# A change to a kernel

A Trainium2 kernel in Tile for eight cores. Each change is traced through the code before it is run; then its result is given, and at the end why.

## The inputs

From the reference program:

~~~python
D_MODEL = 1024
BATCH = 1
SEQ = 512
DEPTH = 2
DIFF_HEADS = 4
DIFF_HD = 64
DIFF_W = DIFF_HEADS * 2 * DIFF_HD
MLA_HEADS = 8
MLA_NOPE = 64
MLA_ROPE = 32
MLA_V = 64
MLA_QK = MLA_NOPE + MLA_ROPE
Q_LORA = 256
KV_LORA = 128
MLA_W = MLA_HEADS * MLA_V
ROPE_THETA = 10000.0
CONV_W = 512
CONV_K = 3
N_BRANCH = 3
PEER_HEADS = 8
N_KEYS = 128
N_EXPERTS = N_KEYS * N_KEYS
PEER_DQ = 256
PEER_DK = PEER_DQ // 2
K_SUB = 16
PEER_TOPK = 16
PEER_CHUNK = 128
PLE_DIM = 256
BLOCK_Q = 128
NORM_EPS = 1e-6
NEG_INF = -1e30
IN_SPLITS = (DIFF_W, DIFF_W, DIFF_W, Q_LORA, KV_LORA, MLA_ROPE, CONV_W, CONV_W, CONV_W, N_BRANCH * D_MODEL)
D_IN = 3 * DIFF_W + Q_LORA + KV_LORA + MLA_ROPE + 3 * CONV_W + N_BRANCH * D_MODEL
kernel_name = "hybrid_diffattn_mla_shortconv_peer"
~~~

The reference program's inputs, by name, type and shape, before any split over the cores:

~~~text
x: bfloat16 [1, 512, 1024]
p: bfloat16 [2, 1, 512, 256]
g_mix: bfloat16 [2, 1024]
w_in: bfloat16 [2, 1024, 6560]
g_diff_q: bfloat16 [2, 64]
g_diff_k: bfloat16 [2, 64]
lam_q1: bfloat16 [2, 64]
lam_k1: bfloat16 [2, 64]
lam_q2: bfloat16 [2, 64]
lam_k2: bfloat16 [2, 64]
g_diff_sub: bfloat16 [2, 128]
g_cq: bfloat16 [2, 256]
w_uq: bfloat16 [2, 256, 768]
g_ckv: bfloat16 [2, 128]
w_ukv: bfloat16 [2, 128, 1024]
g_mla_q: bfloat16 [2, 96]
g_mla_k: bfloat16 [2, 96]
conv_w: bfloat16 [2, 3, 512]
w_br_diff: bfloat16 [2, 512, 1024]
w_br_mla: bfloat16 [2, 512, 1024]
w_br_conv: bfloat16 [2, 512, 1024]
w_out: bfloat16 [2, 1024, 1024]
g_ffn: bfloat16 [2, 1024]
w_query: bfloat16 [2, 1024, 2048]
sub_keys: bfloat16 [2, 2, 8, 128, 128]
u_experts: bfloat16 [2, 16384, 1024]
v_experts: bfloat16 [2, 16384, 1024]
g_ple: bfloat16 [2, 1024]
w_ple_gate: bfloat16 [2, 1024, 1024]
w_ple_proj: bfloat16 [2, 256, 1024]
~~~

## The kernel

This version passes the check below. Parts that the changes do not touch are left out, as marked.

~~~python
import math
import numpy as np
import ml_dtypes
import concourse.bass as bass
from concourse import mybir
F32 = mybir.dt.float32
BF = mybir.dt.bfloat16
FH = mybir.dt.float16
I32 = mybir.dt.int32
AF = mybir.ActivationFunctionType
ALU = mybir.AluOpType
AX = mybir.AxisListType
# ... lines 13 to 17 left out
def input_shard_spec():
    m = CORES
    return {
# ... lines 21 to 23 left out
        "conv_w": (None, None, m),
# ... lines 25 to 32 left out
def _tables():
    t = {}
    t["ident"] = _bf(np.eye(128))
# ... lines 36 to 69 left out
    ob = np.zeros((128, 128), np.float32)
    ob[0:64, 0:64] = 1.0 / 64; ob[64:, 64:] = 1.0 / 64
    t["oblk"] = _bf(ob)
    sm = np.zeros((8, 3, 128), np.float32)
    sm[:, 0] = 1.0 / 1024
    sm[0:4, 1] = 1.0 / 256
    sm[4:6, 2] = 1.0 / 128
    t["sm8"] = sm
    t["iota7"] = np.broadcast_to(np.arange(128, dtype=np.int32)[None, :], (128, 128)).copy()
    t["iobf"] = _bf(np.broadcast_to(np.arange(128, dtype=np.float32)[None, :], (128, 128)))
    sm16 = np.zeros((128, 3, 128), np.float32)
    sm16[0:8] = t["sm8"]
    p = {}
    p["cb1"] = np.concatenate([t["ident"], _bf(sm16.reshape(128, 384))], axis=1)
    p["cb2"] = np.concatenate([t[k] for k in CB2], axis=1)
    p["cbias"] = t["bias"]
    p["cf"] = np.ascontiguousarray(np.concatenate([t["cs"], t["iota7"].view(np.float32)], axis=1))
    s8 = np.zeros((8, 128, 8), np.float32)
    s8[:, 0:64] = t["sel8"]
    p["csel"] = np.ascontiguousarray(np.concatenate([t["sel"], s8], axis=2))
    return p
def kernel(tc, ins, outs):
    nc = tc.nc
    V, S, P, T = nc.vector, nc.scalar, nc.gpsimd, nc.tensor
    TB = _tables()
    dr = {k: nc.inline_tensor(v, name="tb_" + k) for k, v in TB.items()}
    pid = nc.sync.partition_id()
    hid = nc.sync.snap(pid // 2) if False else pid // 2
    MM = T.matmul
    NB = [6, 5, 3]
    UB = 5
    ms_cm = tc.manual_schedule(engines={mybir.EngineType.PE, mybir.EngineType.SP}); ms_cm.__enter__()
    cp_cm = tc.sbuf_pool(name="cp", bufs=1); cp = cp_cm.__enter__()
    wp_cm = tc.sbuf_pool(name="wp", bufs=1); wp = wp_cm.__enter__()
    hp_cm = tc.sbuf_pool(name="hp", bufs=1); hp = hp_cm.__enter__()
    pp_cm = tc.psum_pool(name="pp", bufs=6); pp = pp_cm.__enter__()
    pt_cm = tc.psum_pool(name="pt", bufs=2); pt = pt_cm.__enter__()
    dq = nc.sync
    def ps(shape=(128, 512), dt=F32):
        return pp.tile(list(shape), dt, name="mm", tag="mm")
    def pst(shape=(128, 1024), dt=BF):
        return pt.tile(list(shape), dt, name="tr", tag="tr")
    def cload(key, shape, dt=BF, src=None):
        tl = cp.tile(shape, dt, name="c_" + key)
        dq.dma_start(out=tl[:], in_=src if src is not None else dr[key][:])
        return tl
    cb1 = cload("cb1", [128, 512])
    ident = cb1[:, 0:128]
    sm8 = cb1[0:8, 128:512].rearrange("p (a n) -> p a n", a=3)
    xin = wp.tile([128, 4, 128], BF, name="xin", tag="pin", bufs=1)
    dq.dma_start(out=xin[:], in_=ins["x"][0].rearrange("(a p) d -> p a d", p=128))
    gv = cp.tile([128, 3, 2], BF, name="gv")
    for i, k in enumerate(("g_mix", "g_ffn", "g_ple")):
        dq.dma_start(out=gv[:, i, :], in_=ins[k].rearrange("l p -> p l"), allow_slow_non_contiguous=True)
    gvf = cp.tile([128, 3, 2], F32, name="gvf")
    V.tensor_copy(gvf[:], gv[:])
    ones = cp.tile([128, 128], BF, name="ones")
    V.memset(ones[:], 1.0)
    eps = cp.tile([128, 1], F32, name="eps")
    V.memset(eps[:], 1e-6)
    eps96 = cp.tile([128, 1], F32, name="eps96")
# ... lines 131 to 144 stand in the diff
        wa = wp.tile([128, 8, 256], BF, name="wa")
        wqkv = wp.tile([128, 8, 3, 128], BF, name="wqkv")
        offs = (1536, 2976, 1952, 2464)
        for j in (0, 1):
            dq.dma_start(out=wa[:, :, j * 64:(j + 1) * 64], in_=win[:, :, bass.ds(pid * 64 + offs[j], 64)])
        w["wa"], w["wqkv"] = wa, wqkv
        def rest():
            for j in range(3):
                dq.dma_start(out=wqkv[:, :, j, :], in_=win[:, :, bass.ds(hid * 128 + j * 512, 128)])
            for j in (2, 3):
                dq.dma_start(out=wa[:, :, j * 64:(j + 1) * 64], in_=win[:, :, bass.ds(pid * 64 + offs[j], 64)])
        w["rest"] = rest
        return w
    def load_b0(l, w):
        wu = wp.tile([128, 4, 128], BF, name="wu")
        wkn = wp.tile([128, 2, 128], BF, name="wkn")
        wvv = wp.tile([128, 2, 64], BF, name="wvv")
        P.memset(wkn[:, :, 64:128], 0.0)
        uq = ins["w_uq"][l].rearrange("(r p) m -> p r m", p=64)
        ukv = ins["w_ukv"][l].rearrange("(r p) m -> p r m", p=64)
        for o in (0, 64):
            dq.dma_start(out=wkn[o:o + 64, :, 0:64], in_=ukv[:, :, 0:64])
            dq.dma_start(out=wu[o:o + 64, :, 0:96], in_=uq)
            dq.dma_start(out=wvv[o:o + 64, :, :], in_=ukv[:, :, 64:128])
        P.tensor_copy(wu[:, :, 96:112], wu[:, :, 80:96])
        P.tensor_copy(wu[:, :, 112:128], wu[:, :, 64:80])
        w["wu"], w["wkn"], w["wvv"] = wu, wkn, wvv
    def load_b(l, w):
        win = ins["w_in"][l].rearrange("(k p) c -> p k c", p=128)
        wg = wp.tile([128, 8, 3, 128], BF, name="wg")
        for b in range(3):
            dq.dma_start(out=wg[:, :, b, :], in_=win[:, :, bass.ds(pid * 128 + 3488 + b * 1024, 128)])
        w["wg"] = wg
    def load_c(l, w):
        wbd = wp.tile([128, 4, 128], BF, name="wbd")
        dq.dma_start(out=wbd[:], in_=ins["w_br_diff"][l].rearrange("(h p) d -> p h d", p=128))
        wbm = wp.tile([128, 4, 128], BF, name="wbm")
        dq.dma_start(out=wbm[:], in_=ins["w_br_mla"][l].rearrange("(p j) d -> p j d", j=4))
        wbc = wp.tile([128, 4, 128], BF, name="wbc")
        dq.dma_start(out=wbc[:], in_=ins["w_br_conv"][l].rearrange("(p j) d -> p j d", j=4))
        w["wbd"], w["wbm"], w["wbc"] = wbd, wbm, wbc
        wo = wp.tile([128, 8, 128], BF, name="wo")
        dq.dma_start(out=wo[:], in_=ins["w_out"][l].rearrange("(k p) d -> p k d", p=128))
        w["wo"] = wo
        wqy = wp.tile([128, 8, 256], BF, name="wqy")
        dq.dma_start(out=wqy[:], in_=ins["w_query"][l].rearrange("(k p) d -> p k d", p=128))
        w["wqy"] = wqy
        sk = wp.tile([128, 2, 128], BF, name="sk")
        dq.dma_start(out=sk[:], in_=ins["sub_keys"][l, :, 0].rearrange("a n d -> n a d"))
        w["sk"] = sk
    def load_ple(l, w):
        wpr = wp.tile([128, 2, 128], BF, name="wpr")
        dq.dma_start(out=wpr[:], in_=ins["w_ple_proj"][l].rearrange("(k p) d -> p k d", p=128))
        pin = wp.tile([128, 4, 256], BF, name="pin", tag="pin", bufs=1)
        dq.dma_start(out=pin[:], in_=ins["p"][l, 0].rearrange("(a p) f -> p a f", p=128))
        wpg = wp.tile([128, 8, 128], BF, name="wpg", tag="wpg", bufs=1)
        dq.dma_start(out=wpg[:], in_=ins["w_ple_gate"][l].rearrange("(k p) d -> p k d", p=128))
        w["wpg"], w["wpr"], w["pin"] = wpg, wpr, pin
# ... lines 203 to 228 stand in the diff
            P.tensor_tensor(lp[:, a], lqv[:, a, 0], lqv[:, a, 1], op=ALU.mult)
        ls = cp.tile([128, 2, 2], F32, name="ls")
        V.tensor_reduce(ls[:], lp[:], axis=AX.X, op=ALU.add)
        le = cp.tile([128, 2, 2], F32, name="le")
        S.activation(le[:], ls[:], AF.Exp)
        P.tensor_tensor(nlama[:], le[:, 1], le[:, 0], op=ALU.subtract)
        for l in range(2):
            P.tensor_scalar(nlama[:, l:l + 1], nlama[:, l:l + 1], -LI[l], None, op0=ALU.add)
    def load_gc():
        gc = cp.tile([64, 2, 8], BF, name="gc")
        P.memset(gc[:], 1.0)
        for l in range(2):
            dq.dma_start(out=gc[:, l, 0:4], in_=ins["g_cq"][l].rearrange("(r p) -> p r", p=64), allow_slow_non_contiguous=True)
            dq.dma_start(out=gc[:, l, 4:6], in_=ins["g_ckv"][l].rearrange("(r p) -> p r", p=64), allow_slow_non_contiguous=True)
        gcs = cp.tile([64, 2, 8], F32, name="gcs")
        P.tensor_tensor(gcs[:], gc[:], sel8.unsqueeze(1).to_broadcast([64, 2, 8]), op=ALU.mult)
        gcc = cp.tile([64, 2], F32, name="gcc")
        V.tensor_reduce(gcc[:], gcs[:], axis=AX.X, op=ALU.add)
        return gcc
    def warm(n):
        pw_ = pt.tile([128, 512], F32, name="tr", tag="tr")
        for _ in range(n):
            MM(pw_[:], lhsT=ident, rhs=cb1[:], start=True, stop=True)
    def sumsend(ap, sq, np_, nm):
        p1 = ps()
        MM(p1[0:1, :], lhsT=ones[0:np_, 0:1], rhs=sq[:], start=True, stop=True)
        ss = ap.tile([1, 2, 512], BF, name="ss_" + nm, tag="ss", bufs=1)
        S.activation(ss[:, 0], p1[0:1, :], AF.Copy)
        V.tensor_tensor(ss[:, 1], p1[0:1, :], ss[:, 0], op=ALU.subtract)
        return ss
    def summed(lhs, s8, np_):
        p2 = ps()
        for h in range(2):
            MM(p2[0:np_, :], lhsT=lhs, rhs=s8[:, h, :], start=(h == 0), stop=(h == 1))
        return p2
    def gather_norm(ap, l, which, nm, tr=False, dst=None, mid=lambda: warm(9)):
        xg = ap.tile([128, 512], FH, name="xg_" + nm, tag="b5", bufs=NB[0])
        V.tensor_scalar(xg[:], x32[:], gvf[:, which, l:l + 1], None, op0=ALU.mult)
        sq = ap.tile([128, 512], BF, name="sq_" + nm, tag="b5", bufs=NB[0])
        S.activation(sq[:], x32[:], AF.Square)
        if nm == "b":
            warm(3)
        ss = sumsend(ap, sq, 128, nm)
        XG = dst if dst is not None else hp.tile([128, 8, 512], FH, name="H")
        s8 = hp.tile([8, 2, 512], BF, name="s8a")
        with tc.collective(replica_groups=GRP, shared_outs=[XG[:], s8[:]], sems=2) as cc:
            i0 = cc.remote_dma_broadcast_einops(XG[:], xg[:], remote_sem=cc.sems[0], repeat="R p t -> S p R t")
            i1 = cc.remote_dma_broadcast_einops(s8[:], ss[:], remote_sem=cc.sems[1], repeat="R p h t -> S (R p) h t")
            cc.wait_inc(cc.sems[0], i0, acquire=[XG[:]])
            cc.wait_inc(cc.sems[1], i1, acquire=[s8[:]])
        mid()
        rb = rstd(ap, summed(sm8[:, 0, :], s8, 128)[:], 128, nm)
        if tr:
            return XG, rb, rstd_t(ap, s8, sm8[:, 0, 0:1], nm)
        return XG, rb
    def rstd(ap, p, np_, nm, cols=512, out=None, e=1e-6):
        ln = ap.tile([128, cols], F32, name="rl_" + nm, tag="f5", bufs=NB[1])
        S.activation(ln[0:np_, :], p, AF.Ln, bias=(eps if e == 1e-6 else eps96)[0:np_, :])
        r = out if out is not None else ap.tile([128, cols], F32, name="rr_" + nm, tag="r5", bufs=NB[2])
        S.activation(r[0:np_, :], ln[0:np_, :], AF.Exp, scale=-0.5)
        return r
    def rstd_t(ap, s8, col, nm):
        pt4 = ps()
        for a in range(4):
            for h in range(2):
                MM(pt4[:, a:a + 1], lhsT=s8[:, h, a * 128:(a + 1) * 128], rhs=col, start=(h == 0), stop=(h == 1))
        rt = ap.tile([128, 4], F32, name="rt_" + nm)
        S.activation(rt[:], pt4[:, 0:4], AF.Ln, bias=eps[:])
        S.activation(rt[:], rt[:], AF.Exp, scale=-0.5)
        return rt
    ust, VEs = {}, {}
    def u_load(l, e):
        if e < 16:
            ust[l, e] = wp.tile([128, 1024], BF, name="ust", bufs=UB)
            dq.dma_start(out=ust[l, e][:], in_=ins["u_experts"][l, e * 128:(e + 1) * 128, :])
    def v_load(l, e):
        if e == 0:
            VEs[l] = cp.tile([128, 16, 1024], BF, name="VE")
        dq.dma_start(out=VEs[l][:, e, :], in_=ins["v_experts"][l, e * 128:(e + 1) * 128, :])
    utp = {}
    def ut_pe(l, e):
        utp[e] = pst((128, 8, 128))
        for k in range(8):
            T.transpose(utp[e][:, k, :], ust[l, e][:, k * 128:(k + 1) * 128], ident)
        u_load(l, e + UB)
        if l == 0 and e == 0:
            load_ple(l, ws[l])
    def ut_ev(l, e, act=None):
        if act is False or (act is None and e % 2 == 0):
            V.tensor_copy(UT[:, :, e * 128:(e + 1) * 128], utp[e][:])
        else:
            S.activation(UT[:, :, e * 128:(e + 1) * 128], utp[e][:], AF.Copy)
    def ut_tiles(l, a, b):
        for e in range(a, b):
            ut_pe(l, e)
            ut_ev(l, e)
    w = load_a(0)
    ws = {0: w}
    p0 = pst()
    for a in range(4):
        T.transpose(p0[:, a * 128:(a + 1) * 128], xin[:, a, :], ident)
    V.tensor_copy(x32[:], p0[:, 0:512])
    csel = cload("csel", [128, 10], F32, src=dr["csel"][bass.ds(pid, 1)].rearrange("o p f -> (o p) f"))
    sel, sel8 = csel[:, 0:2], csel[0:64, 2:10]
    gcc = load_gc()
# ... lines 334 to 339 stand in the diff
    cs = cf[:, 0:512]
    iota7 = cf[:, 512:640].bitcast(I32)
    load_g3()
    load_b(0, w)
    lq = load_lq()
    load_c(0, w)
    TC = 4
    iob = cp.tile([128, 128, TC], BF, name="iob")
    P.tensor_copy(iob[:], iobf.unsqueeze(2).to_broadcast([128, 128, TC]))
    ekey = cp.tile([128, 200], I32, name="ekey")
    P.memset(ekey[:], 0)
    UT = cp.tile([128, 8, 2048], BF, name="UT")
    for e in range(UB):
        u_load(0, e)
    for l in range(2):
        gf, nlam = gfa[:, l, :], nlama[:, l:l + 1]
        with tc.sbuf_pool(name="pa%d" % l, bufs=1, reuse_waits="tile") as ap:
            NB[:] = [4, 8, 3]
            f5 = lambda nm, np_=128, cols=512: ap.tile([np_, cols], F32, name=nm, tag="f5", bufs=NB[1])
# ... lines 359 to 365 stand in the diff
                Hn = HA[:].rearrange("p h k (r t) -> p k r h t", r=8)
                s8n = S8A[:].rearrange("c h x (r t) -> c x r h t", r=8)
                Hk = lambda k: Hn[:, k]
                pv = lambda p: p[:].rearrange("p (r h t) -> p r h t", r=8, h=2)
                p2 = ps()
                for h in range(2):
                    MM(pv(p2), lhsT=sm8[:, 0, :], rhs=s8n[:, h], start=(h == 0), stop=(h == 1))
                r = rstd(ap, p2[:], 128, "a")
            wa, wqkv = w["wa"], w["wqkv"]
            msa = tc.manual_schedule(engines={mybir.EngineType.DVE, mybir.EngineType.Activation, mybir.EngineType.Pool}); msa.__enter__()
            def proj(lhs):
                p = ps()
                for k in range(8):
                    MM(pv(p), lhsT=lhs(k), rhs=Hk(k), start=(k == 0), stop=(k == 7))
                return p
            X = {}
            def p_A(): X["A"] = proj(lambda k: wa[:, k, 0:128])
            def p_B(lo=0, hi=8):
                if lo == 0:
                    X["B"] = ps()
                for k in range(lo, hi):
                    MM(pv(X["B"]), lhsT=wa[:, k, 128:256], rhs=Hk(k), start=(k == 0), stop=(k == 7))
            def p_q(): X["q"] = proj(lambda k: wqkv[:, k, 0, :])
            def p_k(): X["k"] = proj(lambda k: wqkv[:, k, 1, :])
            def p_v(): X["v"] = proj(lambda k: wqkv[:, k, 2, :])
            def d_vr():
                X["vt"] = c5("vt")
                V.tensor_tensor(X["vt"][:], X["v"][:], r[:], op=ALU.mult)
            def p_vt():
                X["vT"] = ps((128, 4, 128))
                for a in range(4):
                    MM(X["vT"][:, a, :], lhsT=X["vt"][:, a * 128:(a + 1) * 128], rhs=ident, start=True, stop=True)
            cu = f5("cu", 64)
            csq = c5("csq", 64, dt=BF)
            cT = c5("cT")
            g1 = gcc[:, l:l + 1]
            CT = ap.tile([128, 8, 512], FH, name="CT", tag="XG", bufs=1)
            cs8 = hp.tile([8, 2, 512], BF, name="s8a")
            def c_chain():
                V.tensor_tensor(cu[:], X["A"][0:64, :], r[0:64, :], op=ALU.mult)
                S.activation(csq[:], cu[:], AF.Square)
                V.tensor_scalar(cT[0:64, :], cu[:], g1, None, op0=ALU.mult)
                V.scalar_tensor_tensor(cT[64:128, :], cu[:], g1, cT[0:64, :], op0=ALU.mult, op1=ALU.subtract)
            def c_send():
                css = sumsend(ap, csq, 64, "c")
                with tc.collective(replica_groups=GRP, shared_outs=[CT[:], cs8[:]], sems=2) as cc:
                    i0 = cc.remote_dma_broadcast_einops(CT[:], cT[:], remote_sem=cc.sems[0], repeat="R p t -> S p R t")
                    i1 = cc.remote_dma_broadcast_einops(cs8[:], css[:], remote_sem=cc.sems[1], repeat="R p h t -> S (R p) h t")
                    cc.wait_inc(cc.sems[0], i0, acquire=[CT[:]])
                    cc.wait_inc(cc.sems[1], i1, acquire=[cs8[:]])
            cx = ap.tile([128, 512], F32, name="cx")
            kn = ap.tile([128, 512], FH, name="kn")
            vd = ap.tile([128, 4, 128], FH, name="vd")
            def d_cx():
                V.tensor_tensor(cx[64:128, :], X["A"][64:128, :], r[64:128, :], op=ALU.mult)
                P.tensor_tensor(cx[64:128, :], cx[64:128, :], r[64:128, :], op=ALU.mult)
            def d_q():
                qr = f5("qr")
                V.tensor_tensor(qr[:], X["q"][:], r[:], op=ALU.mult)
                pqv = qr[:].rearrange("p (b s t) -> p b s t", b=2, s=2)
                t1 = ap.tile([128, 2, 128], F32, name="t1", tag="f5", bufs=NB[1])
                V.tensor_scalar(t1[:], pqv[:, :, 0, :], sel[:, 0:1], None, op0=ALU.mult)
# ... lines 428 to 433 left out
            def p_n():
                qsq = X["qsq"]
                X["pn"] = ps()
# ... lines 437 to 443 left out
            def p_n2():
                ksq = X["ksq"]
                X["pn2"] = ps()
# ... lines 447 to 456 left out
            def d_v():
                S.activation(vd[:], X["vT"][:], AF.Copy)
# ... lines 459 to 462 left out
            def conv_u():
                P.memset(u[64:128, 0:2], 0.0)
                V.tensor_tensor(u[64:128, 2:514], X["B"][64:128, :], cx[64:128, :], op=ALU.mult)
            def conv_b():
                X["cbs"] = f5("cbs")
                V.tensor_tensor(X["cbs"][64:128, :], X["B"][0:64, :], r[0:64, :], op=ALU.mult)
            def conv_y():
                X["ys"] = ys = [f5("y%d" % i) for i in range(3)]
                for i in range(3):
                    P.tensor_scalar(ys[i][64:128, :], u[64:128, i:i + 512], cw[64:128, i:i + 1], None, op0=ALU.mult)
            def conv_p():
                ys = X["ys"]
                P.tensor_tensor(ys[0][64:128, :], ys[0][64:128, :], ys[1][64:128, :], op=ALU.add)
                P.tensor_tensor(ys[0][64:128, :], ys[0][64:128, :], ys[2][64:128, :], op=ALU.add)
                P.tensor_tensor(yc[64:128, :], ys[0][64:128, :], X["cbs"][64:128, :], op=ALU.mult)
# ... lines 478 to 485 left out
            def m_rk():
                P.memset(RK[64:128, :], 1.0)
                rstd(ap, summed(sm8[:, 2, 0:64], cs8, 64)[0:64, :], 64, "ckv", out=RK)
            def p_mk():
                X["mk"] = ps()
# ... lines 491 to 493 left out
            def p_mq():
                X["mq"] = ps()
                for c in range(4):
                    MM(X["mq"][:], lhsT=w["wu"][:, c, :], rhs=CT[:, c, :], start=(c == 0), stop=(c == 3))
            def p_mv():
                X["mv"] = ps((128, 4, 64))
# ... lines 500 to 508 left out
            def p_z():
                zzk = X["zzk"]
                X["pz"] = ps()
                MM(X["pz"][0:96, :], lhsT=o96[:, 0:96], rhs=zzk[:], start=True, stop=True)
# ... lines 513 to 520 left out
            def p_zq():
                zzq = X["zzq"]
                X["pzq"] = ps()
                for a in range(4):
                    MM(X["pzq"][:, a:a + 1], lhsT=zzq[:, a * 128:(a + 1) * 128], rhs=o96[:, 0:1], start=True, stop=True)
# ... lines 526 to 529 left out
            def m_rc():
                X["rc"] = rstd_t(ap, cs8, sm8[:, 1, 0:1], "cq")
            def m_rv():
                X["rv"] = rstd_t(ap, cs8, sm8[:, 2, 0:1], "cv")
            def m_k1():
                rrk = rstd(ap, X["pz"][0:96, :], 96, "mk", e=96e-6)
                kq = X["kq"] = f5("kq", 96)
                V.tensor_tensor(kq[:], X["kg"][0:96, :], rrk[0:96, :], op=ALU.mult)
            def m_k2():
                kq = X["kq"]
                S.activation(kh[:, 0, :], kq[:], AF.Copy)
                V.tensor_tensor(kh[:, 1, :], kq[:], kh[:, 0, :], op=ALU.subtract)
            def m_q():
                S.activation(qh[:, 0, :], X["qg"][0:96, :], AF.Copy)
                P.tensor_tensor(qh[:, 1, :], X["qg"][0:96, :], qh[:, 0, :], op=ALU.subtract)
            def m_fq():
                V.tensor_tensor(fq[:], X["pzq"][:, 0:4], X["rc"][:], op=ALU.mult)
                V.tensor_tensor(fq[:], fq[:], X["rc"][:], op=ALU.mult)
                S.activation(fq[:], fq[:], AF.Ln, bias=eps96[:])
                S.activation(fq[:], fq[:], AF.Exp, scale=-0.5)
            def m_f2():
                V.tensor_tensor(fq[:], fq[:], X["rc"][:], op=ALU.mult)
            def m_v():
                V.tensor_tensor(vm[:], X["mv"][:], X["rv"][:].unsqueeze(2).to_broadcast([128, 4, 64]), op=ALU.mult)
# ... lines 554 to 561 left out
            at = ap.tile([128, 6, 128], FH, name="at")
            def d_s(m):
                r0, r1 = 64 * m, 64 * m + 64
                p, ph = [pt.tile([128, 512], F32, name="tr", tag="tr") for _ in range(2)]
                MM(p[:, 0:256], lhsT=ident, rhs=bias[:, 0:256], start=True, stop=False)
                MM(p[:, 0:256], lhsT=X["qn"][r0:r1, 0:128], rhs=kn[r0:r1, 0:256], start=False, stop=True)
                MM(ph[:], lhsT=ident, rhs=bias[:, 256:768], start=True, stop=False)
                MM(ph[:], lhsT=X["qn"][r0:r1, 128:256], rhs=kn[r0:r1, :], start=False, stop=True)
                X["d", m] = (p, ph)
            def d_m(m):
                p, ph = X["d", m]
                V.tensor_reduce(nm[:, m:m + 1], p[:, 0:256], axis=AX.X, op=ALU.max, negate=True)
                V.tensor_scalar(nms[:, m:m + 1], nm[:, m:m + 1], sc, None, op0=ALU.mult)
                V.tensor_reduce(nm[:, 2 + m:3 + m], ph[:], axis=AX.X, op=ALU.max, negate=True)
                V.tensor_scalar(nms[:, 2 + m:3 + m], nm[:, 2 + m:3 + m], sc, None, op0=ALU.mult)
            def d_e(m):
                p, ph = X["d", m]
                S.activation(el[:, m, :], p[:, 0:256], AF.Exp, bias=nms[:, m:m + 1], scale=sc, accum_out=zs[:, m:m + 1])
                S.activation(eh[:, m, :], ph[:], AF.Exp, bias=nms[:, 2 + m:3 + m], scale=sc, accum_out=zs[:, 2 + m:3 + m])
            def d_dg():
# ... lines 582 to 584 left out
                for i in range(4):
                    if i % 2:
                        S.activation(dg[:, i, :], ident, AF.Copy, scale=rz[:, i:i + 1])
                    else:
                        V.tensor_scalar(dg[:, i, :], ident, rz[:, i:i + 1], None, op0=ALU.mult)
            def d_p():
                X["pa"], X["pb"] = ps((128, 4, 128)), ps((128, 4, 128))
# ... lines 592 to 597 left out
            def d_at():
                V.tensor_copy(at[:, 0:2, :], X["pa"][:, 0:2, :])
                S.activation(at[:, 2:6, :], X["pb"][:], AF.Copy)
            YD = ap.tile([128, 2, 8, 128], FH, name="YD")
            def d_o():
                po = X["po"] = ps()
# ... lines 604 to 609 left out
            def d_on():
                X["pon"] = ps()
# ... lines 612 to 628 left out
            def m_s(b):
                pm = X["m", b] = ps()
# ... lines 631 to 633 left out
                MM(pm[:, n - 128:n], lhsT=ident, rhs=mdiag, start=False, stop=True)
            def m_e(b):
# ... lines 636 to 638 left out
                S.activation(em[:, b, 0:n], pm[:, 0:n], AF.Exp, bias=mn2[:, b:b + 1], scale=fq[:, b:b + 1], accum_out=mzs[:, b:b + 1])
            def m_z(b):
                V.reciprocal(mrz[:, b:b + 1], mzs[:, b:b + 1])
                V.tensor_scalar(mdg[:, b, :], ident, mrz[:, b:b + 1], None, op0=ALU.mult)
            def m_t():
                pT = X["pT"] = [ps((128, 4, 128)) for _ in range(3)]
# ... lines 645 to 648 left out
            def m_mt():
                pT = X["pT"]
                S.activation(mt[:, 7:10, :], pT[2][:, 0:3, :], AF.Copy)
                V.tensor_copy(mt[:, 4:7, :], pT[1][:, 0:3, :])
                S.activation(mt[:, 0:4, :], pT[0][:], AF.Copy)
            YM = X["YM"] = ap.tile([128, 4, 512], FH, name="YM", tag="E4", bufs=1)
            def m_o():
                pmo = ps()
                for n_, (kb, o, nb) in enumerate(((0, 0, 4), (1, 4, 3), (2, 7, 2), (3, 9, 1))):
                    MM(pmo[0:64, kb * 128:512], lhsT=vm[:, kb, :], rhs=mt[:, o:o + nb, :], start=(n_ == 0), stop=(n_ == 3))
                ym = c5("ym", 64)
                V.tensor_copy(ym[:], pmo[0:64, :])
                X["cc"] = tc.collective(replica_groups=GRP, shared_outs=[YM[:], YD[:]], sems=2)
                cc = X["ccv"] = X["cc"].__enter__()
                X["im"] = cc.remote_dma_broadcast_einops(YM[:], ym[:], remote_sem=cc.sems[0], repeat="R (i j) t -> S (R i) j t", sizes={"j": 4})
            gs = ap.tile([128, 3, 512], FH, name="gs")
            def g_p(b): X["g", b] = proj(lambda k: w["wg"][:, k, b, :])
            def g_v(b):
                ge = X["ge", b] = f5("ge%d" % b)
                V.tensor_tensor(ge[:], X["g", b][:], r[:], op=ALU.mult)
                (P if b == 1 else V).tensor_scalar(ge[:], ge[:], -80.0, None, op0=ALU.max)
            def g_s(b):
                ge = X["ge", b]
                S.activation(ge[:], ge[:], AF.Exp, scale=-1.0)
                S.activation(ge[:], ge[:], AF.Ln, bias=1.0)
            def g_s2(b):
                S.activation(gs[:, b, :], X["ge", b][:], AF.Exp, scale=-1.0)
            def br_m():
                p = ps()
                for j in range(4):
                    MM(p[:], lhsT=w["wbm"][:, j, :], rhs=YM[:, j, :], start=(j == 0), stop=(j == 3))
                X["m1"] = f5("m1")
                V.tensor_tensor(X["m1"][:], gs[:, 1, :], p[:], op=ALU.mult)
            def br_d():
                YDv = YD[:].rearrange("p b (h s) t -> p h b s t", s=2)
                p = ps()
                for h in range(4):
                    MM(p[:], lhsT=w["wbd"][:, h, :], rhs=YDv[:, h], start=(h == 0), stop=(h == 3))
                X["m0"] = f5("m0")
                V.tensor_tensor(X["m0"][:], gs[:, 0, :], p[:], op=ALU.mult)
            def br_c():
                p = ps()
                for j in range(4):
                    MM(p[:], lhsT=w["wbc"][:, j, :], rhs=YC[:, j, :], start=(j == 0), stop=(j == 3))
                X["m2"] = f5("m2")
                V.tensor_tensor(X["m2"][:], gs[:, 2, :], p[:], op=ALU.mult)
            def br_cm():
                P.tensor_tensor(X["m2"][:], X["m2"][:], X["m1"][:], op=ALU.add)
            MX = ap.tile([128, 2, 8, 256], FH, name="MX", tag="XG", bufs=1)
            def br_send():
                mx = b5("mx", dt=FH)
                with tc.collective(replica_groups=GRP, shared_outs=[MX[:, h] for h in range(2)], sems=2) as cc:
                    wt = []
                    for h in range(2):
                        hs = slice(h * 256, h * 256 + 256)
                        V.tensor_tensor(mx[:, hs], X["m0"][:, hs], X["m2"][:, hs], op=ALU.add)
                        wt.append(cc.remote_dma_broadcast_einops(MX[:, h], mx[:, hs], remote_sem=cc.sems[h], repeat="R p t -> S p R t"))
                    for h in range(2):
                        cc.wait_inc(cc.sems[h], wt[h], acquire=[MX[:, h]])
                hold = ap.tile([1, 2], FH, name="holdA")
                dq.dma_start(out=hold[:], in_=mx[0:1, 510:512])
            def up(*es):
                for e in es:
                    ut_pe(l, e)
            def ue(e, act=None):
                ut_ev(l, e, act)
            n0 = 9 * l
            p_A(); p_q(); c_chain(); c_send(); d_cx(); p_k(); d_q(); p_v(); d_k()
# ... lines 717 to 723 stand in the diff
            br_send(); up(n0); ue(n0, False); up(n0 + 1); ue(n0 + 1, True)
            for e in range(n0 + 2, n0 + 5):
                up(e); ue(e)
            warm(3)
            xg = hp.tile([128, 512], FH, name="xgb")
            sq = hp.tile([128, 512], BF, name="sqb")
            for h in range(2):
                pw = ps()
                hs = slice(h * 256, h * 256 + 256)
                for k in range(8):
                    MM(pw[:, 0:256], lhsT=w["wo"][:, k, :], rhs=MX[:, h, k, :], start=(k == 0), stop=(k == 7))
                V.tensor_tensor(x32[:, hs], x32[:, hs], pw[:, 0:256], op=ALU.add)
                V.tensor_scalar(xg[:, hs], x32[:, hs], gvf[:, 1, l:l + 1], None, op0=ALU.mult)
                S.activation(sq[:, hs], x32[:, hs], AF.Square)
            msa.__exit__(None, None, None)
        skT = wp.tile([128, 2, 128], BF, name="skT")
        prj = hp.tile([128, 512], BF, name="prj", tag="prj", bufs=1)
        def fill_b():
            ptr = pst((128, 8, 128))
            for a in range(2):
                T.transpose(ptr[:, a, :], w["sk"][:, a, :], ident)
            V.tensor_copy(skT[:], ptr[:, 0:2, :])
            ptr = pst((128, 8, 128))
            for a in range(4):
                for f in range(2):
                    T.transpose(ptr[:, f * 4 + a, :], w["pin"][:, a, f * 128:(f + 1) * 128], ident)
            warm(3)
            pTt = ap.tile([128, 2, 512], BF, name="pTt", tag="q2", bufs=1)
            S.activation(pTt[:].rearrange("p f t -> p (f t)"), ptr[:].rearrange("p a t -> p (a t)"), AF.Copy)
            ppj = ps()
            for f in range(2):
                MM(ppj[:], lhsT=w["wpr"][:, f, :], rhs=pTt[:, f, :], start=(f == 0), stop=(f == 1))
            S.activation(prj[:], ppj[:], AF.Copy)
            if l == 0:
                ut_tiles(0, 5, 7)
            else:
                ut_tiles(1, 14, 16)
        with tc.sbuf_pool(name="pb%d" % l, bufs=1, reuse_waits="tile") as ap:
            NB[:] = [2, 1, 1]
            XB = ap.tile([128, 8, 512], FH, name="XB", tag="snd", bufs=2)
            s8 = hp.tile([8, 2, 512], BF, name="s8a")
            ss = ap.tile([1, 2, 512], BF, name="ss_b", tag="ss", bufs=1)
            hss = [slice(h * 256, h * 256 + 256) for h in range(2)]
            with tc.collective(replica_groups=GRP, shared_outs=[XB[:, :, hs] for hs in hss] + [s8[:, :, hs] for hs in hss], sems=4) as cc:
                wt = []
                for h, hs in enumerate(hss):
                    wt.append(cc.remote_dma_broadcast_einops(XB[:, :, hs], xg[:, hs], remote_sem=cc.sems[h], repeat="R p t -> S p R t"))
                warm(2)
                for h, hs in enumerate(hss):
                    p1 = ps()
                    MM(p1[0:1, 0:256], lhsT=ones[:, 0:1], rhs=sq[:, hs], start=True, stop=True)
                    S.activation(ss[:, 0, hs], p1[0:1, 0:256], AF.Copy)
                    V.tensor_tensor(ss[:, 1, hs], p1[0:1, 0:256], ss[:, 0, hs], op=ALU.subtract)
                    wt.append(cc.remote_dma_broadcast_einops(s8[:, :, hs], ss[:, :, hs], remote_sem=cc.sems[2 + h], repeat="R p h t -> S (R p) h t"))
                for h, hs in enumerate(hss):
                    cc.wait_inc(cc.sems[h], wt[h], acquire=[XB[:, :, hs]])
                for h, hs in enumerate(hss):
                    cc.wait_inc(cc.sems[2 + h], wt[2 + h], acquire=[s8[:, :, hs]])
            fill_b()
            r = rstd(ap, summed(sm8[:, 0, :], s8, 128)[:], 128, "b")
            H = hp.tile([128, 8, 512], FH, name="H")
            qT = ap.tile([128, 2, 512], FH, name="qT", tag="q2", bufs=1)
            r16 = ap.tile([128, 512], FH, name="r16", tag="r16", bufs=1)
            S.activation(r16[:], r[:], AF.Copy)
            for k in range(8):
                (P if k in (4, 7) else V).tensor_tensor(H[:, k, :], XB[:, k, :], r16[:], op=ALU.mult)
            AT = ap.tile([128, 2, 16, 8, 32], FH, name="AT")
            def u_tile(e):
                pu = ps()
                for k in range(8):
                    MM(pu[:], lhsT=UT[:, k, e * 128:(e + 1) * 128], rhs=H[:, k, :], start=(k == 0), stop=(k == 7))
                S.activation(AT[:, :, e].rearrange("p h r t -> p r h t"), pu[:].rearrange("p (r h t) -> p r h t", r=8, h=2), AF.Gelu)
            for a in range(2):
                pqy = ps()
# ... lines 798 to 801 left out
            for t2 in range(2):
                pss = ps((128, 4, 128))
# ... lines 804 to 806 left out
                V.scalar_tensor_tensor(se[:, 2 * t2:2 * t2 + 2].rearrange("p a b n -> p (a b) n"), pss[:].bitcast(I32), -128,
                                       iota7[:].unsqueeze(1).to_broadcast([128, 4, 128]), op0=ALU.bitwise_and, op1=ALU.bitwise_or)
# ... lines 809 to 814 left out
            dq.dma_start(out=hold[:], in_=qT[0:1, 1, 0:2])
# ... lines 816 to 840 left out
            V.tensor_tensor(cv[:, :, off:off + 6].rearrange("p g (a b) -> p g a b", b=2),
                            T0[:, :, 5:8].unsqueeze(3).to_broadcast([128, 8, 3, 2]),
                            T1[:, :, 0:2].unsqueeze(2).to_broadcast([128, 8, 3, 2]), op=ALU.add)
# ... lines 844 to 880 left out
            V.tensor_tensor(sp[:, :, 2, :], gvw, rg[:].unsqueeze(2).to_broadcast([128, 4, 16]), op=ALU.mult)
            ptr = pst((128, 1024))
            for tt in range(4):
                T.transpose(ptr[0:48, tt * 128:(tt + 1) * 128], sp[:, tt].rearrange("p c k -> p (c k)"), ident)
            sps = ap.tile([48, 8, 64], BF, name="sps")
            V.tensor_copy(sps[:].rearrange("p s t -> p (s t)"), ptr[0:48, 0:512])
# ... lines 887 to 896 left out
            dq.dma_start(out=hold[:], in_=spr[0:1, 0, 0:2])
# ... lines 898 to 900 left out
            for hf in range(2):
                Gs = ap.tile([128, 8, 16, 32], FH, name="Gs", tag="snd", bufs=2)
                Gv = Gs[:].rearrange("p s i t -> p t (s i)")
                for c2 in range(32 // TC):
# ... lines 905 to 907 left out
                    bc = lambda j: spr[:, j, t0:t0 + TC].unsqueeze(1).to_broadcast([128, 128, TC])
# ... lines 909 to 911 left out
                    for g4 in range(TC // 4):
                        pg = ps((128, 4, 128))
# ... lines 914 to 916 left out
                        S.activation(Gv[:, tq:tq + 4, :], pg[:], AF.Copy)
# ... lines 918 to 933 left out
            def v_half(hf, lo, hi, Os):
                for dt in range(lo, hi):
                    pvv = ps()
# ... lines 937 to 940 left out
                    else:
                        S.activation(Os[:, dt, :], pvv[:, 0:256], AF.Copy)
# ... lines 943 to 948 left out
            def v_add(hf, Or):
                prs = ps()
                for r_ in range(8):
                    MM(prs[:, 0:256], lhsT=ident, rhs=Or[:, r_, :], start=(r_ == 0), stop=(r_ == 7))
# ... lines 953 to 959 left out
            def half_pre(which, ll, hf, nm):
# ... lines 961 to 964 left out
                p1 = ps()
                MM(p1[0:1, 0:256], lhsT=ones[:, 0:1], rhs=sq[:], start=True, stop=True)
                ss = ap.tile([1, 2, 256], BF, name="ss_" + nm, tag="ss" if which else "cand", bufs=1)
                S.activation(ss[:, 0], p1[0:1, 0:256], AF.Copy)
                V.tensor_tensor(ss[:, 1], p1[0:1, 0:256], ss[:, 0], op=ALU.subtract)
                return xg, ss
            def half_send(jobs):
                with tc.collective(replica_groups=GRP, shared_outs=[o for j_ in jobs for o in j_[1::2]], sems=len(jobs) * (len(jobs[0]) // 2)) as cc:
                    wt = []
                    for j_ in jobs:
                        for src, dst in zip(j_[0::2], j_[1::2]):
                            sm_ = cc.sems[len(wt)]
                            nd = len(src.shape)
# ... lines 978 to 983 left out
            def ple(hf, Hc, s8):
                pgp = ps()
                for k in range(8):
                    MM(pgp[:, 0:256], lhsT=w["wpg"][:, k, :], rhs=Hc[:, k, :], start=(k == 0), stop=(k == 7))
                p2 = ps()
# ... lines 989 to 994 left out
                S.activation(ge[:], ge[:], AF.Exp, scale=-1.0)
                S.activation(ge[:], ge[:], AF.Ln, bias=1.0)
                S.activation(ge[:], ge[:], AF.Exp, scale=-1.0)
                V.tensor_tensor(rt_(ge), rt_(ge), hv(prj, hf), op=ALU.mult)
                V.tensor_tensor(hv(x32, hf), hv(x32, hf), rt_(ge), op=ALU.add)
            if l == 0:
                HA = hp.tile([128, 2, 8, 256], FH, name="H")
                S8A = hp.tile([8, 2, 2, 256], BF, name="s8a")
            else:
                XO = hp.tile([128, 2, 2, 1024], BF, name="XO", tag="H")
            def nxt(hf):
# ... lines 1006 to 1010 left out
                ptr = pst((128, 1024))
                for a in range(2):
                    T.transpose(ptr[:, a * 128:(a + 1) * 128], xo[:, a * 128:(a + 1) * 128], ident)
                xt = ap.tile([128, 2, 1, 128], BF, name="xt", tag="msk", bufs=1)
                V.tensor_copy(xt[:].rearrange("p a i d -> p (a i d)"), ptr[:, 0:256])
                return (xt[:], XO[:, hf])
            def store(hf, XO):
                for r_ in range(8):
                    dq.dma_start(out=outs[0][0, r_ * 64 + hf * 32:r_ * 64 + hf * 32 + 32, :],
                                 in_=XO[(r_ % 4) * 32:(r_ % 4) * 32 + 32, r_ // 4, :])
            def fill(a, b, n, n0):
# ... lines 1022 to 1024 left out
                if n:
                    warm(n)
# ... lines 1027 to 1043 left out
            warm(3)
# ... lines 1045 to 1052 left out
            if l == 0:
                warm(10)
# ... lines 1055 to 1065 left out
~~~

## The check

Each version is built for the chip and then run in the instruction-level simulator with its race detector on. The run must end, and the outputs must be finite and agree with the reference within bounds. A version can fail by a data race, a semaphore race, a deadlock, NaN or inf, wrong values, a read of memory that it has not written, or a refusal by the build. The simulator fills memory that was never written with NaN and refuses most reads of bytes that still belong to an earlier tile. Tile gives a tile its slot at its first write; tiles of one tag take their slots in the order in which the code first writes them, while other ready work may be reordered; a deadlock over slots is found when the kernel is built. The race detector takes semaphore waits and drains, with what follows from them, as order. Queue order serves between TensorE's matmuls and transposes, except in the row-tile case below; on another engine it does not order a compute instruction's write after an earlier compute instruction's read, whatever the distance. It also counts as data races, when nothing orders them, two engines on one PSUM bank and 32-partition quadrant, reads included; two matmuls from different row tiles of one tiling mode into one bank and quadrant; and two Pool instructions in which different Q7 cores both read or both write the same 16 partitions, the cores being counted from each operand's start partition. A wait on an engine's compute instruction covers its earlier compute instructions. Most reads of SBUF or PSUM bytes last written under another tensor's name are refused, padding included.

## Change 1, to the kernel above

~~~diff
--- before.py
+++ after.py
@@ -131,14 +131,6 @@
     V.memset(eps96[:], 96e-6)
     tc.keep_in_program_order(S.preload_act_table_set(LNEXP))
     x32 = hp.tile([128, 512], F32, name="x32")
-    gl = lambda k: ins[k].rearrange("l d -> d l").unsqueeze(2)
-    g8 = cp.tile([128, 2, 8], BF, name="g8")
-    P.memset(g8[:], 0.0)
-    def load_g1():
-        for m in range(2):
-            for j, k in enumerate(("g_diff_q", "g_diff_k")):
-                S.dma_start(out=g8[64 * m:64 * m + 64, :, j:j + 1], in_=gl(k), allow_slow_non_contiguous=True)
-    load_g1()
     def load_a(l):
         w = {}
         win = ins["w_in"][l].rearrange("(k p) c -> p k c", p=128)
@@ -203,26 +195,37 @@
     LI = [0.8 - 0.6 * math.exp(-0.3 * l) for l in range(2)]
     gfa = cp.tile([128, 2, 8], F32, name="gf")
     nlama = cp.tile([128, 2], F32, name="nlam")
-    def load_g2():
-        for j, k in ((1, "g_mla_k"), (0, "g_mla_q")):
-            for d0, s0, n in ((0, 0, 96), (96, 80, 16), (112, 64, 16)):
-                S.dma_start(out=g8[d0:d0 + n, :, 2 + j:3 + j], in_=gl(k)[s0:s0 + n], allow_slow_non_contiguous=True)
+    grow = hp.tile([8, 3, 128], BF, name="grow", tag="prj", bufs=1)
+    P.memset(grow[:], 0.0)
+    def load_g1():
+        for b, ks in ((0, ("g_diff_q", "g_diff_k")), (1, ("g_mla_q", "g_mla_k"))):
+            for j, k in enumerate(ks):
+                dq.dma_start(out=grow[2 * j:2 * j + 2, b, 0:ins[k].shape[1]], in_=ins[k][:])
+        P.tensor_copy(grow[0:4, 0, 64:128], grow[0:4, 0, 0:64])
+        P.tensor_copy(grow[0:4, 1, 96:112], grow[0:4, 1, 80:96])
+        P.tensor_copy(grow[0:4, 1, 112:128], grow[0:4, 1, 64:80])
     def load_g3():
-        dq.dma_start(out=g8[:, :, 4:5], in_=gl("g_diff_sub"), allow_slow_non_contiguous=True)
-        for l in range(2):
-            dq.dma_start(out=g8[64:128, l, 5:8], in_=ins["conv_w"][l].rearrange("k p -> p k"), allow_slow_non_contiguous=True)
+        dq.dma_start(out=grow[0:2, 2, :], in_=ins["g_diff_sub"][:])
+        dq.dma_start(out=grow[2:8, 2, 64:128], in_=ins["conv_w"][:].rearrange("l k p -> (l k) p"))
     def load_lq():
         lq = wp.tile([128, 4, 2, 64], BF, name="lq", tag="wpg", bufs=1)
         for i, k in enumerate(("lam_q1", "lam_k1", "lam_q2", "lam_k2")):
             dq.dma_start(out=lq[:, i], in_=ins[k][:].unsqueeze(0).to_broadcast([128, 2, 64]))
         return lq
     def gains_gf():
-        P.tensor_copy(gfa[:, :, 0:4], g8[:, :, 0:4])
-        P.tensor_scalar(gfa[:, :, 3:4], gfa[:, :, 3:4], 96.0 ** 0.5, None, op0=ALU.mult)
+        ptr = pst((128, 2, 8))
+        for b in range(2):
+            T.transpose(ptr[:, b, 0:4], grow[0:4, b, :], ident[0:4, 0:4])
+        for b in range(2):
+            S.activation(gfa[:, :, 2 * b:2 * b + 2], ptr[:, b, 0:4].rearrange("p (j l) -> p l j", l=2), AF.Copy)
+        S.activation(gfa[:, :, 3:4], gfa[:, :, 3:4], AF.Copy, scale=96.0 ** 0.5)
+    def gains_g2():
+        ptr = ps((128, 8), BF)
+        T.transpose(ptr[:, 0:8], grow[:, 2, :], ident[0:8, 0:8])
+        for l in range(2):
+            S.activation(gfa[:, l, 4:5], ptr[:, l:l + 1], AF.Copy, scale=1.0 - LI[l])
+        S.activation(gfa[:, :, 5:8], ptr[:, 2:8].rearrange("p (l k) -> p l k", l=2), AF.Copy)
     def gains_lam():
-        P.tensor_copy(gfa[:, :, 4:8], g8[:, :, 4:8])
-        for l in range(2):
-            P.tensor_scalar(gfa[:, l, 4:5], gfa[:, l, 4:5], 1.0 - LI[l], None, op0=ALU.mult)
         lp = hp.tile([128, 2, 2, 64], F32, name="lp", tag="prj", bufs=1)
         lqv = lq[:].rearrange("p (a b) l f -> p a b l f", a=2)
         for a in range(2):
@@ -334,6 +337,7 @@
     cb2 = cload("cb2", [128, 768])
     w["rest"]()
     mdiag, krs, oblk, o96, o128, iobf = [cb2[:, i * 128:(i + 1) * 128] for i in range(6)]
+    load_g1()
     load_b0(0, w)
     cf = cload("cf", [128, 640], F32)
     bias = cload("cbias", [128, 768], src=dr["cbias"][bass.ds(pid, 1)].rearrange("o p f -> (o p) f"))
@@ -359,7 +363,7 @@
             b5 = lambda nm, np_=128, cols=512, dt=BF: ap.tile([np_, cols], dt, name=nm, tag="b5", bufs=NB[0])
             c5 = lambda nm, np_=128, cols=512, dt=FH: ap.tile([np_, cols], dt, name=nm, tag="c5", bufs=3)
             if l == 0:
-                H, r = gather_norm(ap, l, 0, "a", mid=lambda: (warm(9), load_g2()))
+                H, r = gather_norm(ap, l, 0, "a")
                 Hk = lambda k: H[:, k, :]
                 pv = lambda p: p[:]
             else:
@@ -717,7 +721,7 @@
             if l == 0:
                 gains_gf()
             p_n(); d_qn(); p_n2(); d_kr(); d_kn(); p_mk(); m_rk(); p_mq(); d_vr(); m_zk(); d_s(0); p_B(0, 4); m_qg(); m_qsq(); m_kg()
-            p_z(); m_k1(); m_q(); p_B(4, 8); p_vt(); conv_u(); conv_b(); m_k2(); g_p(1); m_rc(); p_zq(); m_fq(); d_m(0); (gains_lam() if l == 0 else None); d_v(); m_f2(); conv_y()
+            p_z(); m_k1(); m_q(); p_B(4, 8); p_vt(); (gains_g2() if l == 0 else None); conv_u(); conv_b(); m_k2(); g_p(1); m_rc(); p_zq(); m_fq(); d_m(0); (gains_lam() if l == 0 else None); d_v(); m_f2(); conv_y()
             m_s(3); d_e(0); m_e(3); m_s(2); g_v(1); m_e(2); d_s(1); d_m(1); d_e(1); m_s(1); m_e(1); m_s(0); m_e(0); conv_p()
             g_p(2); d_dg(); d_p(); m_z(3); m_z(2); m_z(1); m_z(0); m_rv(); p_mv(); d_at(); m_t(); m_v(); m_mt(); d_o(); m_o(); g_s(1)
             d_on(); g_v(2); g_p(0); d_y(); g_s2(1); g_s(2); g_s2(2); g_v(0); br_c(); g_s(0); g_s2(0); br_m(); br_cm(); br_d()
~~~

### Trace

1. The hunks in order.
- Hunk 1 removes `gl`, `g8`, its memset, the old `load_g1` and its call.
- Hunk 2 adds `grow` [8,3,128] BF in hp under tag "prj" with one buffer. It rewrites `load_g1` and `load_g3` to fill rows, and `gains_gf` transposes into a "tr" PSUM tile. A new `gains_g2` transposes into an "mm" tile. `gains_lam` loses its `gfa` lines.
- Hunk 3 calls `load_g1()` after `w["rest"]()`.
- Hunk 4 drops `load_g2` from `mid`, so the default `warm(9)` applies.
- Hunk 5 inserts `gains_g2` after `p_vt()` for l = 0.

2. Removed names. `g8` had readers only in the old `gains_gf` and `gains_lam`, and both are replaced. `gl` fed only the three old loaders. `load_g2` had one call, now gone. No printed line still uses any of these.

3. Filling `grow`. `P.memset(grow[:], 0.0)` covers 8 partitions × 768 bytes. In `load_g1`, b=0 j=0 writes rows 0:2, columns 0:64, from `g_diff_q` [2,64]; j=1 writes rows 2:4 from `g_diff_k`. For b=1, `g_mla_q` and `g_mla_k` are [2,96] and fill columns 0:96. Row index is therefore 2j+l.
The three Pool copies fill 64:128 from 0:64, then 96:112 from 80:96 and 112:128 from 64:80. The removed code had `(96, 80, 16), (112, 64, 16)`, so the contents match.
In `load_g3`, rows 0:2 of block 2 take `g_diff_sub` [2,128]. Rows 2:8 take six rows of 64 from `conv_w`, whose local shape is [2,3,64] by the shard spec `(None, None, m)` with eight cores. Row 2+3l+k lands in columns 64:128, and columns 0:64 stay zero from the memset. All of `grow` is written under its own name.

4. Ordering of those writes. The memset, the DMAs and the copies overlap in one tile, so Tile generates waits from the access history. Could the Pool copies collide across Q7 cores? Source and destination both start at partition 0 and cover four partitions, so only core 0 touches data; the memset covers eight partitions, again core 0.

5. Transposes in `gains_gf`. Input `grow[0:4, b, :]` has K=4 and 128 columns, the identity is `ident[0:4, 0:4]`, and the output is [128,4] BF, the same dtype as the input. The Trainium skill's PSUM page says a 2-byte transpose writes two slots as one 4-byte word, so an odd count zeroes the half-word after the last element, and several runs of odd length or an odd start misplace data. Here block b starts at byte 16b and holds four elements, so both pairs are aligned words. The second transpose may clear written bits in the bank but not data, and `ut_pe` packs eight transposes the same way before one read. Both use the row tile at partition 0, so no row-tile conflict exists between them.

6. Could ACT read block 0 while PE writes block 1 in the same bank? Both are one tile. Tile's bank tracking serializes a same-bank pair of two engines within a tensor, so the wait covers it.

7. Values in `gfa`. `ptr[:, b, 0:4].rearrange("p (j l) -> p l j", l=2)` maps column 2j+l to [l,j], written to `gfa[:, :, 2b:2b+2]`. For b=1, j=1, l=1 that is column 3 of layer 1, the `g_mla_k` gain, as before. Column 3 is then multiplied in place by 96**0.5 on ACT. That is an ACT read after an ACT write, which Tile orders with a semaphore. fp32 output and an immediate scale on Copy are ordinary operands.

8. `gains_g2`. Input is [8,128], identity 8×8, output eight BF elements, or 16 bytes from the start of a bank, an even count. ACT reads `ptr[:, l:l+1]`; for l=1 that begins at byte 2. Is that legal? The skill's PSUM page allows ScalarE reads of any dtype at a multiple of the element size, and a bf16 read at 2 bytes past a word was measured right. `ptr[:, 2:8]` as (l k) gives columns 5:8 per layer, with conv taps on partitions 64:128. The scale 1-LI[l] equals the old factor.

9. First reads of columns 4:8. Previously they were produced in `gains_lam`. Now they are produced earlier in the same printed line, before `conv_y()`. The line defining `cw` is left out, but nothing in the printed order reads these columns earlier than before. Columns 0:4 are still made at the same point, before `d_qn`.

10. Tag "prj". First writes run `grow`, `lp` in `gains_lam`, `prj` in `fill_b`. Can `lp` wait for ever on `grow`? The last reader of `grow` is the PE transpose in `gains_g2`, after `p_vt` and before `g_p(1)`. It needs only loaded rows and an "mm" slot. `gains_lam` follows on Pool, so the release precedes the need. The slot stays 1024 bytes, since `lp` and `prj` need 1024 and `grow` needs 768.

11. "mm" slots at `gains_g2`, six in all. Alive in program terms are B (read by `conv_u`, `conv_b` later) and vT (read by `d_v` later). The projections q, k, v and A are read by functions already called. mk and mq have functions named for them earlier (`m_zk`, `m_qg`; partly left out), and pz was read by `m_k1`. Even if mk and mq remained counted, B, vT, mk, mq and the new tile make five. Its readers are ACT instructions issued directly after, so it is freed before `m_rc` and `p_zq`. Next, `g_p(1)`, `m_rc` and `p_zq` add three to B and vT, fitting with room. No cycle closes.

12. "tr" slots, two. `gains_gf` takes one, released by two ACT copies that precede `d_s(0)` in order. `d_s(0)` takes both slots after that. Earlier `warm` tiles have no reader beyond PE.

13. Queues. PE reaches the `gains_gf` transposes after `p_v`, while SP issued the `load_g1` DMAs before layer 0 began, their data depending only on a Pool memset without inputs. ACT in `gains_g2` waits for PE past `p_vt`, whose `vt` comes from `d_vr` earlier on DVE. None of these depends on later ACT or Pool work.

14. Weighing. No certain or possible fault emerged. The riskiest access is the narrow PSUM transpose output with its 2-byte-offset read in `gains_g2`; `T.transpose(ptr[:, 0:8], ...)` closes it with an even, aligned run, and reads need only element alignment. Remaining doubt lies in left-out readers of the "mm" tiles and of `gfa`. The forecast is that the version will pass.

Verdict before the run: it passes the check (chance of passing: 87 in 100).

### Result

The version passed the check.

## Why change 1 passed

A near version deadlocked:

~~~text
concourse.bass_interp.DeadlockException: Deadlock detected!
Tile tr_446 (needed by I-447, InstMatmult from kernel.py::224) is waiting for a slot of tag 'tr' (without tag= or offset=, a tile's tag is its name) of pool 'pt' (bufs=2); all of that tag's slots are held by tr_408, tr_409.
Tile lp_491 (needed by I-492, InstTensorTensor from kernel.py::232) is waiting for a slot of tag 'prj' of pool 'hp' (bufs=1); all of that tag's slots are held by grow_133.
If the tiles on a line above must be live at the same time, raise bufs= for their tag or give some of them another tag.
[cut]
~~~

From that version to this one:

~~~diff
--- before.py
+++ after.py
@@ -221,5 +221,5 @@
         S.activation(gfa[:, :, 3:4], gfa[:, :, 3:4], AF.Copy, scale=96.0 ** 0.5)
     def gains_g2():
-        ptr = pst((128, 8))
+        ptr = ps((128, 8), BF)
         T.transpose(ptr[:, 0:8], grow[:, 2, :], ident[0:8, 0:8])
         for l in range(2):
~~~

The easiest place to break was the PSUM tile of `gains_g2`, called between `p_vt()` and `conv_u()`. By then `d_s(0)` has run, and its line `p, ph = [pt.tile([128, 512], F32, name="tr", tag="tr") for _ in range(2)]` holds both slots of pool `pt`. They stay held until `d_m(0)` and `d_e(0)` read them, and both calls come after `gains_g2`.

The near version wrote `ptr = pst((128, 8))`. Its message says `tr_446` waits while tr_408 and tr_409 hold the tag; of the printed lines only `d_s` makes two such tiles with nothing between them, as the consecutive numbers ask, so these are the `d_s(0)` pair. PE and ACT follow program order there. The transpose waits for a slot that only `d_m(0)`, later on the line, and `d_e(0)`, on the next line, can free, and the ACT reads of `d_e(0)` stand behind the ACT copies of `gains_g2`, which wait for the transpose.

The second waiter follows from this: `lp_491` needs the single "prj" slot, held by `grow_133`, whose last reader is that stuck transpose. `gains_lam` comes after `d_m(0)` and before `d_e(0)`.

The deciding rule comes from the code and the message: a tile cannot be placed when all its tag's slots are held until work that is ordered behind that tile's own instructions. `ptr = ps((128, 8), BF)` takes one of six "mm" slots instead, and the passing build shows one is obtained. With the transpose able to run, `grow` is released before `lp` is needed.

The trace in hindsight. The forecast was right. Steps 10 and 11 decided it: the transpose needs only loaded rows and an "mm" slot, and one is free. Step 12 saw that "`d_s(0)` takes both slots" but did not connect this to the choice of `ps` over `pst` in `gains_g2`.

Step 11's "B, vT, mk, mq and the new tile make five" is an upper count: it keeps mk and mq because some of their readers are left out, and five still fits the six slots. The passing build agrees. 

The pass settles the doubt over "mm" slots and, for the simulator, the `gfa` readers. Behaviour on a chip: not run.

To carry over. When a PSUM tile is added in the middle of manually ordered work, check which tiles hold its tag's slots at that point and whether their last readers come later in the order; do the same for a one-buffer tag whose release depends on the new tile's writer.
